# A change to a kernel

A Trainium2 kernel in Tile for eight cores. Each change is traced through the code before it is run; then its result is given, and at the end why.

## The inputs

From the reference program:

~~~python
D_MODEL = 1024
BATCH = 1
SEQ = 512
DEPTH = 1
CHUNK = 64
N_META = 16
META_PAD = CHUNK - N_META
Q_BLOCK = 128
FOX_HEADS = 8
FOX_HEAD_DIM = 64
FOX_WIDTH = FOX_HEADS * FOX_HEAD_DIM
GDN_HEADS = 8
GDN_HEAD_DIM = 64
GDN_WIDTH = GDN_HEADS * GDN_HEAD_DIM
GDN_CONV = 4
D_FF = 2816
FFN_CONV = 3
IN_SPLITS = (3 * FOX_WIDTH, FOX_HEADS, 3 * GDN_WIDTH, GDN_WIDTH, GDN_HEADS, GDN_HEADS, 2 * D_MODEL)
IN_WIDTH = 3 * FOX_WIDTH + FOX_HEADS + 4 * GDN_WIDTH + 2 * GDN_HEADS + 2 * D_MODEL
RMS_EPS = 1e-6
NEG_INF = -1e30
kernel_name = "hybrid_fox_gdn_convffn_meta"
_first_inputs = setup_float32
_narrow_inputs = setup_float32
~~~

The reference program's inputs, by name, type and shape, before any split over the cores:

~~~text
x: bfloat16 [1, 512, 1024]
meta_tokens: bfloat16 [16, 1024]
w_in: bfloat16 [1, 1024, 5656]
fgt_bias: bfloat16 [1, 8]
gdn_conv_w: bfloat16 [1, 4, 1536]
gdn_a_log: bfloat16 [1, 8]
gdn_dt_bias: bfloat16 [1, 8]
gdn_norm_w: bfloat16 [1, 64]
gate_bias: bfloat16 [1, 2048]
w_branch_fox: bfloat16 [1, 512, 1024]
w_branch_gdn: bfloat16 [1, 512, 1024]
w_out: bfloat16 [1, 1024, 1024]
norm_mix_w: bfloat16 [1, 1024]
norm_ffn_w: bfloat16 [1, 1024]
ffn_w_up: bfloat16 [1, 1024, 5632]
ffn_conv_w: bfloat16 [1, 3, 5632]
ffn_conv_b: bfloat16 [1, 5632]
ffn_w_down: bfloat16 [1, 2816, 1024]
norm_final_w: bfloat16 [1024]
~~~

## The kernel

This version passes the check below. Parts that the changes do not touch are left out, as marked.

~~~python
import numpy as np
import ml_dtypes
from concourse import mybir
import concourse.bass as bass
BF = mybir.dt.bfloat16
F = mybir.dt.float32
AF = mybir.ActivationFunctionType
OP = mybir.AluOpType
GROUPS = [list(range(8))]
EPS = 1e-6
NEG = -1e30
P = 106
NB = 5
T = P * NB
HALF = [(0, 3), (3, 2)]
KA = 6
LEVELS = (2, 4, 8, 16, 32, 64)
def input_shard_spec():
    return {}
def _consts():
    i = np.arange(128)
    p, f = i[:, None], i[None, :]
    ident = (p == f).astype(np.float32)
    blocks = [np.where(f > p, NEG, 0.0),
              np.where(f < p, NEG, 0.0),
              -(((p % 2 == 0) & (f == p + 1)).astype(np.float32))]
    for b in LEVELS:
        m = (((p // b) % 2 == 1) & (f // b == p // b - 1)).astype(np.float32)
        blocks.append(-m.T)
    eye = np.zeros((128, 192))
    eye[:64, 64:128] = np.eye(64)
    blocks.append(eye)
    cb = np.concatenate(blocks, 1).astype(ml_dtypes.bfloat16)
    triu = (p <= f).astype(np.float32)
    stril = (p > f).astype(np.float32)
    pair = (p % 64 == f % 64).astype(np.float32)
    cf = np.concatenate([triu, stril, pair], 1).astype(ml_dtypes.bfloat16)
    return ident.astype(ml_dtypes.bfloat16), cb, cf
def kernel(tc, ins, outs, dbg=None):
    nc = tc.nc
    out = outs[0]
    V, S, G, PE, SP = nc.vector, nc.scalar, nc.gpsimd, nc.tensor, nc.sync
# ... lines 43 to 45 left out
    cf_d = nc.inline_tensor(cf_np, name="cf_tab")
    pid = SP.partition_id()
    with tc.sbuf_pool(name="sb", bufs=1) as sb, tc.sbuf_pool(name="wk", bufs=2) as wk, \
            tc.psum_pool(name="pp", bufs=6) as pp, tc.psum_pool(name="pq", bufs=1) as pq:
        def ps(shape, dt=F, name="ps"):
            return pp.tile(shape, dt, tag="ps", name=name)
        def mm(o, l, r, start=True, stop=True):
            PE.matmul(o, l, r, start=start, stop=stop, skip_group_check=True)
        x = ins["x"][0]
        meta = ins["meta_tokens"]
        w_in = ins["w_in"][0]
        identb_t = sb.tile([128, 128], BF, name="identb")
        cb = sb.tile([128, cb_np.shape[1]], BF, name="cb")
        cfb = sb.tile([128, 384], BF, name="cfb")
        identf_t = sb.tile([128, 128], F, name="identf")
        cf = sb.tile([128, 384], F, name="cf")
        S.dma_start(out=identb_t[:], in_=ci_d[:, :])
        junkA = sb.tile([128, 1024], BF, name="junkA")
        wz = sb.tile([128, 128], BF, name="wz")
        V.memset(wz[:], 0.0)
        xt = [sb.tile([P, 1024], BF, name=f"xt{b}") for b in range(NB)]
        V.memset(xt[4][96:P, :], 0.0)
        SP.dma_start(out=xt[0][0:16], in_=meta[:, :])
        SP.dma_start(out=xt[0][16:P], in_=x[0:90, :])
        for b in range(1, NB):
            n = min(P, 528 - b * P)
            SP.dma_start(out=xt[b][0:n], in_=x[b * P - 16:b * P - 16 + n, :])
        prowm = sb.tile([8, 128], BF, name="prowm")
        S.dma_start(out=prowm[:], in_=ins["norm_mix_w"][0].rearrange("(k p) -> k p", p=128))
        prow = sb.tile([32, 192], BF, name="prow")
        V.memset(prow[:], 0.0)
        def wload(name, cols):
            n = sum(c[1] for c in cols)
            t = sb.tile([128, 8, n], BF, name=name)
            o = 0
            for off, c in cols:
                SP.dma_start(out=t[:, :, o:o + c], in_=w_in[:, bass.ds(off, c)].rearrange("(k p) c -> p k c", p=128))
                o += c
            return t
        w_gqk = wload("w_gqk", [(pid * 64 + 1544, 64), (pid * 64 + 1544 + 512, 64)])
        w_nat = wload("w_nat", [(pid + 3592, 1), (pid + 3600, 1), (pid + 1536, 1), (pid * 64 + 3080, 64), (pid * 64 + 1024, 64)])
        hs = sb.tile([128, 4], BF, name="hs")
        V.memset(hs[:], 0.0)
        SP.dma_start(out=prow[0:4, :].rearrange("t (i c) -> t i c", i=3), in_=ins["gdn_conv_w"][0].rearrange("t (i c) -> t i c", i=3)[:, :, bass.ds(pid * 64, 64)])
        w_vq = wload("w_vq", [(pid * 64 + 1544 + 1024, 64), (pid * 64, 64)])
        SP.dma_start(out=hs[:, 2:3], in_=ins["gdn_dt_bias"][:, bass.ds(pid, 1)].partition_broadcast(128))
        SP.dma_start(out=hs[:, 3:4], in_=ins["gdn_a_log"][:, bass.ds(pid, 1)].partition_broadcast(128))
        SP.dma_start(out=hs[:, 0:1], in_=ins["fgt_bias"][:, bass.ds(pid, 1)].partition_broadcast(128))
        SP.dma_start(out=cfb[:], in_=cf_d[:, :])
        SP.dma_start(out=cb[:], in_=cb_d[:, :])
        w_fk = wload("w_fk", [(pid * 64 + 512, 64)])
        nw = sb.tile([128, 64], BF, name="nw")
        SP.dma_start(out=nw[:], in_=ins["gdn_norm_w"][0:1, :].partition_broadcast(128))
        xown = sb.tile([66, 1024], BF, name="xown")
        SP.dma_start(out=xown[0:64], in_=x[bass.ds(pid * 64, 64), :])
        SP.dma_start(out=xown[64:66], in_=meta[14:16, :])
        SP.dma_start(out=prow[8:16, 0:128], in_=ins["norm_ffn_w"][0].rearrange("(k p) -> k p", p=128))
        SP.dma_start(out=prow[16:32, 0:128], in_=ins["gate_bias"][0].rearrange("(k p) -> k p", p=128))
        w_gate = [sb.tile([128, 8, 1024], BF, name=f"w_gate{i}", tag=f"big{i}") for i in range(2)]
        for i in range(2):
            for k in range(0, 8, 2):
                SP.dma_start(out=w_gate[i][:, k:k + 2], in_=w_in[k * 128:(k + 2) * 128, 3608 + 1024 * i:4632 + 1024 * i].rearrange("(k p) c -> p k c", p=128))
        w_br = []
        for nm in ("w_branch_fox", "w_branch_gdn"):
            t = sb.tile([128, 4, 1024], BF, name=nm)
            SP.dma_start(out=t[:], in_=ins[nm][0].rearrange("(p e) c -> p e c", e=4))
            w_br.append(t)
        w_o = sb.tile([128, 8, 1024], BF, name="w_o")
        for k in range(0, 8, 2):
            SP.dma_start(out=w_o[:, k:k + 2], in_=ins["w_out"][0][k * 128:(k + 2) * 128].rearrange("(k p) c -> p k c", p=128))
        w_up = [sb.tile([128, 8, 352], BF, name=f"w_up{g}") for g in range(2)]
        for g in range(2):
            for k in range(0, 8, 4):
                SP.dma_start(out=w_up[g][:, k:k + 4], in_=ins["ffn_w_up"][0][k * 128:(k + 4) * 128, bass.ds(pid * 352 + g * 2816, 352)].rearrange("(k p) c -> p k c", p=128))
        KR = [128, 128, 96]
        prow2 = sb.tile([24, 128], BF, name="prow2")
        V.memset(prow2[:], 0.0)
        fw, fb = ins["ffn_conv_w"][0], ins["ffn_conv_b"]
        for g in range(2):
            for k in range(3):
                r0 = g * 12 + k * 4
                SP.dma_start(out=prow2[r0:r0 + 3, 0:KR[k]], in_=fw[:, bass.ds(pid * 352 + g * 2816 + k * 128, KR[k])])
                SP.dma_start(out=prow2[r0 + 3:r0 + 4, 0:KR[k]], in_=fb[:, bass.ds(pid * 352 + g * 2816 + k * 128, KR[k])])
        w_dn = sb.tile([128, 3, 1024], BF, name="w_dn")
        SP.dma_start(out=w_dn[:, 0:2], in_=ins["ffn_w_down"][0][bass.ds(pid * 352, 256), :].rearrange("(k p) c -> p k c", p=128))
        SP.dma_start(out=w_dn[0:96, 2], in_=ins["ffn_w_down"][0][bass.ds(pid * 352 + 256, 96), :])
        wfb = sb.tile([128, 512], BF, name="wfb")
        nf = ins["norm_final_w"].rearrange("(c n) -> c n", c=2)
        for ch in range(2):
            SP.dma_start(out=wfb[ch * 64:(ch + 1) * 64], in_=nf[ch:ch + 1, :].partition_broadcast(64))
        identb = identb_t[:]
        foxm = cb[:, 0:128]
        maskT = cb[:, 128:256]
        m1T = cb[:, 256:384]
        mT = [cb[:, 384 + 128 * i:512 + 128 * i] for i in range(6)]
        esel = cb[0:64, 1152:1344]
        V.tensor_copy(identf_t[:], identb)
        identf = identf_t[:]
        triu = cf[:, 0:128]
        stril = cf[:, 128:256]
        pairm = cf[:, 256:384]
        onesf = sb.tile([128, 128], F, name="onesf")
        V.memset(onesf[:], 1.0)
        onesb = sb.tile([128, 1], BF, name="onesb")
        V.memset(onesb[:], 1.0)
        nhalf = sb.tile([128, 8], F, name="nhalf")
        V.memset(nhalf[:], -0.5)
        phalf = sb.tile([128, 8], F, name="phalf")
        V.memset(phalf[:], 0.5)
        cst = sb.tile([128, 4], F, name="cst")
        V.memset(cst[:, 1:2], 1.0)
        junkV = sb.tile([128, 1024], BF, name="junkV")
        hTa = [sb.tile([128, KA, n * P], BF, name=f"hTa{h}") for h, (b0, n) in enumerate(HALF)]
        hTb = [sb.tile([128, 8 - KA, n * P], BF, name=f"hTb{h}") for h, (b0, n) in enumerate(HALF)]
        def hTk(h, k):
            return hTa[h][:, k] if k < KA else hTb[h][:, k - KA]
        ss = [sb.tile([P, n], F, name=f"ss{h}") for h, (b0, n) in enumerate(HALF)]
        rstd = [sb.tile([P, n], F, name=f"rstd{h}") for h, (b0, n) in enumerate(HALF)]
        rbc = [sb.tile([128, n * P], F, name=f"rbc{h}") for h, (b0, n) in enumerate(HALF)]
        mixw_t = sb.tile([128, 8], F, name="mixw")
        mixw = mixw_t[:]
        def mixload():
            ptm = ps([128, 8], BF, "ptm")
            PE.transpose(ptm[:], prowm[:], identb[0:8, 0:8])
            V.tensor_copy(mixw_t[:], ptm[:])
        def blk(h, j):
            b = HALF[h][0] + j
            p = ps([128, KA, P], BF, "xT")
            p2 = ps([128, 8 - KA, P], BF, "xT2")
            for k in range(8):
                PE.transpose(p[:, k] if k < KA else p2[:, k - KA], xt[b][:, k * 128:(k + 1) * 128], identb[0:P, 0:P])
            V.tensor_tensor(hTa[h][:, :, j * P:(j + 1) * P], p[:, 0:KA], mixw[:, 0:KA].unsqueeze(2).to_broadcast([128, KA, P]), OP.mult)
            for k in range(KA, 8):
                S.activation(hTb[h][:, k - KA, j * P:(j + 1) * P], p2[:, k - KA], AF.Copy, scale=mixw[:, k:k + 1])
        def sqs(h, j):
            b = HALF[h][0] + j
            acc = ss[h][:, j:j + 1]
            if b % 2 == 0:
                S.activation(junkA[0:P, :], xt[b][:], AF.Square, accum_out=acc)
            else:
                V.tensor_tensor_reduce(junkV[0:P, :], xt[b][:], xt[b][:], 1.0, 0.0, OP.mult, OP.add, acc)
        def stat(h):
            n = HALF[h][1]
            V.tensor_scalar(ss[h][:], ss[h][:], 1.0 / 1024, EPS, OP.mult, OP.add)
            G.tensor_tensor(rstd[h][:], ss[h][:], nhalf[0:P, 0:n], OP.pow)
        def rbcs(h):
            n = HALF[h][1]
            pr = ps([128, n * P], F, "pr")
            for j in range(n):
                mm(pr[:, j * P:(j + 1) * P], rstd[h][:, j:j + 1].to_broadcast([P, 128]), identf[0:P, 0:P])
            S.copy(rbc[h][:], pr[:])
        def proj(w, h, M, lo=0):
            n = HALF[h][1] * P
            p = ps([128, n], F, "proj")
            for k in range(8):
                mm(p[lo:lo + M], w[:, k, :], hTk(h, k), start=k == 0, stop=k == 7)
            return p
        uqk = [sb.tile([128, 3 + n * P], BF, name=f"uqk{h}") for h, (b0, n) in enumerate(HALF)]
        uvq = [sb.tile([128, 3 + n * P], BF, name=f"uvq{h}") for h, (b0, n) in enumerate(HALF)]
        V.memset(uqk[0][:, 0:3], 0.0)
        V.memset(uvq[0][:, 0:3], 0.0)
        def evac(u, h, p):
            n = HALF[h][1] * P
            V.tensor_tensor(u[h][:, 3:3 + n], p[:], rbc[h][:], OP.mult)
            if h == 0:
                V.tensor_copy(u[1][:, 0:3], u[0][:, 3 * P:3 * P + 3])
        nall = sb.tile([P, NB, 131], F, name="nall")
        znat = nall[:, :, 3:67]
        vnat = sb.tile([P, NB, 64], BF, name="vnat")
        fba = nall
        def nat(h):
            b0, n = HALF[h]
            for j in range(n):
                b = b0 + j
                p = ps([P, 131], F, "nat")
                for k in range(8):
                    mm(p[:], hTk(h, k)[:, j * P:(j + 1) * P], w_nat[:, k, :], start=k == 0, stop=k == 7)
                V.tensor_scalar(nall[:, b], p[:], rstd[h][:, j:j + 1], None, OP.mult)
        hsf = sb.tile([128, 4], F, name="hsf")
        y = sb.tile([P, NB, 2], F, name="y")
        e1 = sb.tile([P, NB, 2], F, name="e1")
        A_ = sb.tile([128, 1], F, name="A_")
        beta = sb.tile([P, NB], F, name="beta")
        sp = sb.tile([P, NB, 2], F, name="sp")
        g = sb.tile([P, NB], F, name="g")
        spf = sb.tile([P, NB], F, name="spf")
        def soft():
            V.tensor_scalar(y[:, :, 0], fba[:, :, 2], hsf[0:P, 0:1], -1.0, OP.add, OP.mult)
            V.tensor_scalar(y[:, :, 1], fba[:, :, 1], hsf[0:P, 2:3], None, OP.add)
            S.activation(e1[:], y[:], AF.Abs)
            S.activation(e1[:], e1[:], AF.Exp, scale=-1.0)
            S.activation(A_[:], hsf[:, 3:4], AF.Exp)
            S.activation(beta[:], fba[:, :, 0], AF.Tanh, scale=0.5)
            S.activation(e1[:], e1[:], AF.Ln, bias=cst[0:P, 1:2])
        def soft1():
            V.scalar_tensor_tensor(sp[:], y[:], 0.0, e1[:], OP.max, OP.add)
            V.tensor_scalar(g[:], sp[:, :, 1], A_[0:P], -1.0, OP.mult, OP.mult)
            for h, (b0, n) in enumerate(HALF):
                V.tensor_tensor(gl_[h][:], stril[0:P, 0:P].unsqueeze(1).to_broadcast([P, n, P]),
                                g[:, b0:b0 + n].unsqueeze(2).to_broadcast([P, n, P]), OP.mult)
            G.tensor_scalar(beta[:], beta[:], 0.5, 0.5, OP.mult, OP.add)
            G.tensor_copy(spf[:], sp[:, :, 0])
        pgs = []
        def decay_mm():
            pg = ps([P, 2, NB], F, "pg")
            mm(pg[:, 0], triu[0:P, 0:P], g[:])
            mm(pg[:, 1], onesf[0:P, 0:P], g[:])
            pgs.append(pg)
        ge = sb.tile([P, 3, NB], F, name="ge")
        e = sb.tile([P, 3, NB], F, name="e")
        def decay():
            pg = pgs[0]
            V.tensor_copy(ge[:, 0], pg[:, 0])
            V.tensor_copy(ge[:, 2], pg[:, 1])
            V.tensor_tensor(ge[:, 1], ge[:, 2], ge[:, 0], OP.subtract)
            S.activation(e[:], ge[:], AF.Exp)
        DT = [sb.tile([P, n, P], F, name=f"DT{h}") for h, (b0, n) in enumerate(HALF)]
        gl_ = [sb.tile([P, n, P], F, name=f"gl{h}") for h, (b0, n) in enumerate(HALF)]
        def dts(h):
            b0, n = HALF[h]
            W = ps([P, n, P], F, "W")
            mm(W[:], identb[0:P, 0:P], maskT[0:P, 0:P].unsqueeze(1).to_broadcast([P, n, P]), True, False)
            for i in range(n):
                mm(W[:, i], gl_[h][:, i], triu[0:P, 0:P], False, i == n - 1)
            return lambda: S.activation(DT[h][:], W[:], AF.Exp)
        par = sb.tile([128, 8], F, name="par")
        cdq = [sb.tile([128, 128], BF, name=f"cdq{j}") for j in range(4)]
        cdv = [sb.tile([64, 64], BF, name=f"cdv{j}") for j in range(4)]
        def cwts():
            pt = ps([128, 2, 4], BF, "pt")
            PE.transpose(pt[:, 0], prow[0:4, 0:128], identb[0:4, 0:4])
            PE.transpose(pt[0:64, 1], prow[0:4, 128:192], identb[0:4, 0:4])
            V.tensor_copy(par[:, 0:4], pt[:, 0])
            V.tensor_copy(par[0:64, 4:8], pt[0:64, 1])
            for j in range(4):
                V.tensor_scalar(cdq[j][:], identb, par[:, j:j + 1], None, OP.mult)
            for j in range(4):
                S.activation(cdv[j][:], identb[0:64, 0:64], AF.Copy, scale=par[0:64, 4 + j:5 + j])
        kvT = [sb.tile([128, n * P], BF, name=f"kvT{h}") for h, (b0, n) in enumerate(HALF)]
        qT = [sb.tile([64, n * P], BF, name=f"qT{h}") for h, (b0, n) in enumerate(HALF)]
        sqk = [sb.tile([64, n * P], BF, name=f"sqk{h}") for h, (b0, n) in enumerate(HALF)]
        sqq = [sb.tile([64, n * P], BF, name=f"sqq{h}") for h, (b0, n) in enumerate(HALF)]
        def conv(h, kv):
# ... lines 289 to 301 left out
            th = wk.tile([128, 3 * P], F, name="th")
            def fin_():
                S.activation(th[0:M, 0:n], p[:], AF.Tanh, scale=0.5)
                V.scalar_tensor_tensor(d[:], th[0:M, 0:n], 1.0, p[:], OP.add, OP.mult)
                if kv:
                    V.tensor_tensor(sqk[h][:], d[0:64], d[0:64], OP.mult)
                else:
                    S.activation(sqq[h][:], d[0:64], AF.Square)
            return fin_
        zs = sb.tile([P, NB, 64], F, name="zs")
        nwf = sb.tile([128, 64], F, name="nwf")
        dd = [dict(), dict()]
        def gdn(h):
            b0, n = HALF[h]
            r = dd[h]
            def t_(shape, dt, name):
                return sb.tile(shape, dt, name=f"{name}_{h}")
            def ck(t, i):
                return t[:, i * P:(i + 1) * P]
            def bcm(m):
                return m[0:P, 0:P].unsqueeze(1).to_broadcast([P, n, P])
# ... lines 323 to 325 left out
            KK = ps([P, n, P], F, "KK")
# ... lines 327 to 335 left out
            NT = t_([P, n, P], BF, "NT")
# ... lines 337 to 341 left out
            U = wk.tile([P, n, P], BF, name=f"U{h}")
# ... lines 343 to 354 left out
            Tt = wk.tile([P, n, P], BF, name=f"T{h}")
# ... lines 356 to 359 left out
            for li in range(6):
# ... lines 361 to 363 left out
                X = wk.tile([P, n, P], BF, name=f"X{h}")
# ... lines 365 to 373 left out
                if not last:
# ... lines 375 to 378 left out
                    Tt = wk.tile([P, n, P], BF, name=f"T{h}")
                    S.copy(Tt[:], pT[:])
                Un = wk.tile([P, n, P], BF, name=f"U{h}")
                V.tensor_tensor(Un[:], pU[:], U[:], OP.add)
                U = Un
# ... lines 384 to 390 left out
                    def bce(i):
                        return ce[:, i].unsqueeze(2).to_broadcast([P, n, 64])
# ... lines 393 to 395 left out
                if li == 3:
                    KQ = ps([P, n, P], F, "KQ")
                    for i in range(n):
                        mm(KQ[:, i], ck(kvT[h], i)[0:64], ck(qT[h], i))
                    AT = t_([P, n, P], BF, "AT")
                    for i in range(n):
                        V.scalar_tensor_tensor(AT[:, i], KQ[:, i], c[:, i:i + 1], DT[h][:, i], OP.mult, OP.mult)
                if li == 4:
# ... lines 404 to 406 left out
                    qe = t_([P, n], F, "qe")
                    V.tensor_scalar(qe[:], css[:, 0:n], 64e-6, 64 * 4e-12, OP.mult, OP.add)
                yield
            pv = ps([P, n, 128], F, "pv")
# ... lines 411 to 415 left out
            vk = t_([P, n, 128], BF, "vk")
            S.copy(vk[:], pv[:])
            kcd = t_([64, n, P], BF, "kcd")
            V.tensor_copy(kcd[:], pk[:])
# ... lines 420 to 426 left out
            Bs = t_([64, n, 64], F, "Bs")
            S.copy(Bs[:], pB[:])
            MT = t_([64, n, 64], BF, "MT")
            for i in range(n):
                V.scalar_tensor_tensor(MT[:, i], identf[0:64, 0:64], e[0:64, 2, b0 + i:b0 + i + 1], pM[:, i], OP.mult, OP.add)
            r.update(U=U, rhs=rhs, AT=AT, qe=qe, Bs=Bs, kcd=kcd, MT=MT)
            yield
        onf = sb.tile([P, NB, 64], BF, name="onf")
        fk = sb.tile([128, T], BF, name="fk")
        nc8 = sb.tile([P, T], F, name="nc8")
        def slots(dst, src):
            pot = ps([64, T], BF, "pot")
            for b in range(NB):
                PE.transpose(pot[:, b * P:(b + 1) * P], src[:, b], identb[0:P, 0:P])
            V.tensor_copy(dst[:, :, 0:64], pot[:, 16:528].rearrange("p (s t) -> p s t", s=8))
            V.tensor_copy(dst[:, :, 64:66], pot[:, 14:16].unsqueeze(1).to_broadcast([64, 8, 2]))
        def a2a(dst, src):
            with tc.collective(replica_groups=GROUPS, shared_outs=[dst[:]], sems=1) as cc:
                inc = cc.remote_dma_broadcast_einops(dst[:], src[:], remote_sem=cc.sems[0], rearrange="R (d e) S f -> S (R d) e f", sizes={"e": 4})
                cc.wait_inc(cc.sems[0], inc, acquire=[dst[:]])
        osl = [sb.tile([64, 8, 66], BF, name=f"osl{i}") for i in range(2)]
        orc = [sb.tile([128, 4, 66], BF, name=f"orc{i}") for i in range(2)]
        pre = sb.tile([P, NB], F, name="pre")
        def fkp(h):
            b0, n = HALF[h]
            p = proj(w_fk, h, 64, 64)
            V.tensor_tensor(fk[64:128, b0 * P:(b0 + n) * P], p[64:128], rbc[h][64:128], OP.mult)
        def prefix():
            G.memset(pre[:, 0:1], 0.0)
            for b in range(4):
                G.tensor_tensor(pre[:, b + 1:b + 2], pre[:, b:b + 1], spf[:, b:b + 1], OP.add)
        def csum(h):
            b0, n = HALF[h]
            pc = ps([P, n, P], F, "pc")
            for i in range(n):
                mm(pc[:, i], spf[:, b0 + i:b0 + i + 1].to_broadcast([P, P]), triu[0:P, 0:P], True, False)
                mm(pc[:, i], pre[:, b0 + i:b0 + i + 1].to_broadcast([P, P]), onesf[0:P, 0:P], False, True)
            S.activation(nc8[:, b0 * P:(b0 + n) * P], pc[:].rearrange("p n t -> p (n t)"), AF.Copy, scale=8.0)
        def foxb(b):
            h = 0 if b < 3 else 1
            j = b - HALF[h][0]
            nk = (b + 1) * P
            lq = uvq[h][64:128, 3 + j * P:3 + (j + 1) * P]
            pieces = [(0, nk)] if nk <= 512 else [(0, 4 * P), (4 * P, P)]
            s2 = wk.tile([P, T], F, name="s2")
            mx = wk.tile([P, 2], F, name="mx")
            for pi, (k0, w) in enumerate(pieces):
                sp_ = pq.tile([128, 512], F, name="S_", tag="S_") if pi == 0 else ps([128, 512], F, "S_2")
# ... lines 475 to 483 left out
            pb = wk.tile([P, T], BF, name="pb")
            lsum = wk.tile([P, 1], F, name="lsum")
# ... lines 486 to 491 left out
            PT = wk.tile([P, NB, P], BF, name="PT")
# ... lines 493 to 499 left out
        def foxy():
            for q in range(2):
                py = ps([128, 4, 66], F, "pyf")
                for k in range(4):
                    for ee in range(4):
                        mm(py[:, k], w_br[0][:, ee, (q * 4 + k) * 128:(q * 4 + k + 1) * 128], orc[0][:, ee], ee == 0, ee == 3)
                V.scalar_tensor_tensor(mf[q][:], gth[0][:, q * 4:q * 4 + 4], 1.0, py[:], OP.add, OP.mult)
                yield
        mf = [sb.tile([128, 4, 66], F, name=f"mf{q}") for q in range(2)]
        gth = [sb.tile([128, 8, 66], F, name=f"gth{gi}") for gi in range(2)]
        parl = sb.tile([128, 32], F, name="parl")
        ffnw = parl[:, 8:16]
        gb = sb.tile([128, 16], F, name="gb")
        hTo = sb.tile([128, 8, 66], BF, name="hTo")
        def gates_pre():
            so_ = sb.tile([66, 1], F, name="sown")
            S.activation(junkA[0:66, :], xown[:], AF.Square, accum_out=so_[:])
            V.tensor_scalar(so_[:], so_[:], 1.0 / 1024, EPS, OP.mult, OP.add)
            G.tensor_tensor(so_[:], so_[:], nhalf[0:66, 0:1], OP.pow)
            V.tensor_scalar(nwf[:], nw[:], 0.5, None, OP.mult)
            zt = sb.tile([P, NB, 64], F, name="zt", tag="junkV")
            S.activation(zt[:], znat, AF.Tanh, scale=0.5)
            V.scalar_tensor_tensor(zs[:], zt[:], 1.0, znat, OP.add, OP.mult)
            G.tensor_tensor(zs[:], zs[:], nwf[0:P].unsqueeze(1).to_broadcast([P, NB, 64]), OP.mult)
            yield
            ptl = ps([128, 32], BF, "ptl")
            PE.transpose(ptl[:], prow[:, 0:128], identb[0:32, 0:32])
            V.tensor_copy(parl[:], ptl[:])
            xnf = sb.tile([66, 1024], F, name="xnf")
            V.tensor_scalar(xnf[:], xown[:], so_[:], None, OP.mult)
            V.tensor_scalar(gb[:], parl[:, 16:32], 0.5, None, OP.mult)
            yield
            for q in range(2):
                p = ps([128, 4, 66], F, "xoT")
                for k in range(4):
                    PE.transpose(p[:, k], xnf[:, (q * 4 + k) * 128:(q * 4 + k + 1) * 128], identf[0:66, 0:66])
                V.tensor_tensor(hTo[:, q * 4:q * 4 + 4], p[:], mixw[:, q * 4:q * 4 + 4].unsqueeze(2).to_broadcast([128, 4, 66]), OP.mult)
                yield
        def gates():
            for q in range(4):
                p = ps([128, 4, 66], F, "pgt")
                for k4 in range(4):
                    cc_ = q * 4 + k4
                    for k in range(8):
                        mm(p[:, k4], w_gate[cc_ // 8][:, k, (cc_ % 8) * 128:(cc_ % 8 + 1) * 128], hTo[:, k], k == 0, k == 7)
                    if k4 % 2 == 1:
                        yield
                for k4 in range(4):
                    cc_ = q * 4 + k4
                    S.activation(gth[cc_ // 8][:, cc_ % 8], p[:, k4], AF.Tanh, scale=0.5, bias=gb[:, cc_:cc_ + 1])
                yield
        def chain(*gs):
            for g_ in gs:
                yield from g_
# ... lines 554 to 561 left out
        def step(s):
            if id(s) in done:
                return
            try:
                next(s)
            except StopIteration:
                done.add(id(s))
        ET = mybir.EngineType
        with tc.manual_schedule(engines={ET.PE, ET.Activation, ET.DVE, ET.Pool}):
            pw_ = pq.tile([128, 512], F, name="pw_", tag="pw_")
            def warm(c):
                for i in range(c):
                    mm(pw_[:].rearrange("p (a b) -> p a b", a=4), wz[:], wz[:].unsqueeze(1).to_broadcast([128, 4, 128]), True, True)
            warm(7)
            mixload()
            blk(0, 0)
# ... lines 578 to 651 left out
            S0 = sb.tile([64, NB, 64], BF, name="Sst")
# ... lines 653 to 660 left out
            og = sb.tile([P, NB, 64], BF, name="og")
            for h, (b0, n) in enumerate(HALF):
# ... lines 663 to 669 left out
                vn = sb.tile([P, n, 64], BF, name=f"vn{h}")
# ... lines 671 to 673 left out
            for h, (b0, n) in enumerate(HALF):
# ... lines 675 to 683 left out
                qs = sb.tile([P, n, 64], F, name=f"qs{h}")
                o_ = sb.tile([P, n, 64], F, name=f"o_{h}")
                for i in range(n):
                    b = b0 + i
                    if b:
                        S.activation(qs[:, i], po1[:, i], AF.Copy, scale=e[:, 0, b:b + 1])
                    else:
                        V.memset(qs[:, i], 0.0)
                V.tensor_tensor(o_[:], po2[:], qs[:], OP.add)
                so = sb.tile([P, n], F, name=f"so{h}")
                for i in range(n):
                    S.activation(junkA[0:P, 0:64], o_[:, i], AF.Square, accum_out=so[:, i:i + 1])
                V.scalar_tensor_tensor(so[:], so[:], 1.0 / 64, r["qe"][:], OP.mult, OP.add)
                G.tensor_tensor(so[:], so[:], nhalf[0:P, 0:n], OP.pow)
                V.tensor_tensor(o_[:], o_[:], zs[:, b0:b0 + n], OP.mult)
                V.tensor_tensor(og[:, b0:b0 + n], o_[:], so[:].unsqueeze(2).to_broadcast([P, n, 64]), OP.mult)
                step(gt)
            for _ in range(60):
# ... lines 702 to 706 left out
        mr = [sb.tile([128, 4, 66], BF, name=f"mr{q}") for q in range(2)]
        for q in range(2):
# ... lines 709 to 712 left out
            mg = sb.tile([128, 4, 66], F, name=f"mg{q}")
            V.scalar_tensor_tensor(mg[:], gth[1][:, q * 4:q * 4 + 4], 1.0, py[:], OP.add, OP.mult)
            V.tensor_tensor(mr[q][:], mg[:], mf[q][:], OP.add)
        h1 = sb.tile([66, 1024], F, name="h1", tag="xnf")
        for c in range(2):
            p = ps([66, 512], F, "pw")
            for k in range(8):
                mm(p[:], mr[k // 4][:, k % 4], w_o[:, k, c * 512:(c + 1) * 512], k == 0, k == 7)
            V.scalar_tensor_tensor(h1[:, c * 512:(c + 1) * 512], p[:], 0.5, xown[:, c * 512:(c + 1) * 512], OP.mult, OP.add)
        s1 = sb.tile([66, 2], F, name="s1")
        S.activation(junkA[0:66, 0:512], h1[:, 0:512], AF.Square, accum_out=s1[:, 0:1])
        S.activation(junkA[0:66, 512:1024], h1[:, 512:1024], AF.Square, accum_out=s1[:, 1:2])
        r1 = sb.tile([66, 1], F, name="r1")
        V.tensor_tensor(r1[:], s1[:, 0:1], s1[:, 1:2], OP.add)
        V.tensor_scalar(r1[:], r1[:], 1.0 / 1024, EPS, OP.mult, OP.add)
        r2 = sb.tile([66, 1], F, name="r2")
        G.tensor_tensor(r2[:], r1[:], nhalf[0:66, 0:1], OP.pow)
        h2 = sb.tile([66, 1024], BF, name="h2", tag="xt2")
        V.tensor_scalar(h2[:], h1[:], r2[:], None, OP.mult)
        ph = ps([128, 8, 66], BF, "ph")
        for k in range(8):
            PE.transpose(ph[:, k], h2[:, k * 128:(k + 1) * 128], identb[0:66, 0:66])
        h2s = sb.tile([128, 8, 66], BF, name="h2s")
        V.tensor_tensor(h2s[:], ph[:], ffnw.unsqueeze(2).to_broadcast([128, 8, 66]), OP.mult)
        h2f = sb.tile([128, 8, 514], BF, name="h2f", tag="big0")
        V.tensor_copy(h2f[:, :, 0:2], h2s[:, :, 64:66])
        with tc.collective(replica_groups=GROUPS, shared_outs=[h2f[:]], sems=1) as cc:
            inc = cc.remote_dma_broadcast_einops(h2f[:, :, 2:514], h2s[:, :, 0:64], remote_sem=cc.sems[0], repeat="R p k f -> S p k (R f)")
            cc.wait_inc(cc.sems[0], inc, acquire=[h2f[:]])
        h1h = sb.tile([64, 1024], BF, name="h1h", tag="xt0")
        h1l = sb.tile([64, 1024], BF, name="h1l", tag="xt1")
        S.copy(h1h[:], h1[0:64])
        V.tensor_tensor(h1l[:], h1[0:64], h1h[:], OP.subtract)
        pt2 = ps([128, 32], BF, "pt2")
        PE.transpose(pt2[:, 0:24], prow2[:], identb[0:24, 0:24])
        par2 = sb.tile([128, 24], F, name="par2")
        V.tensor_copy(par2[:], pt2[:, 0:24])
        actT = [sb.tile([128, 512], BF, name=f"actT{k}") for k in range(3)]
        for k in range(3):
            R_ = KR[k]
            for hf in range(2):
                cv = []
                for gi in range(2):
                    p = ps([R_, 258], F, "pu")
                    for kk in range(8):
                        mm(p[:], w_up[gi][:, kk, k * 128:k * 128 + R_], h2f[:, kk, hf * 256:hf * 256 + 258], kk == 0, kk == 7)
                    pc0 = gi * 12 + k * 4
                    a0 = wk.tile([128, 256], F, name=f"a0{gi}", tag=("s2","a01")[gi])
                    S.activation(a0[0:R_], p[:, 2:258], AF.Identity, scale=par2[0:R_, pc0 + 2:pc0 + 3], bias=par2[0:R_, pc0 + 3:pc0 + 4])
                    V.scalar_tensor_tensor(a0[0:R_], p[:, 1:257], par2[0:R_, pc0 + 1:pc0 + 2], a0[0:R_], OP.mult, OP.add)
                    V.scalar_tensor_tensor(a0[0:R_], p[:, 0:256], par2[0:R_, pc0:pc0 + 1], a0[0:R_], OP.mult, OP.add)
                    cv.append(a0)
                th = wk.tile([128, 256], F, name="thf", tag="th")
                S.activation(th[0:R_], cv[0][0:R_], AF.Tanh, scale=0.5)
                V.scalar_tensor_tensor(th[0:R_], th[0:R_], 1.0, cv[0][0:R_], OP.add, OP.mult)
                G.tensor_tensor(actT[k][0:R_, hf * 256:(hf + 1) * 256], th[0:R_], cv[1][0:R_], OP.mult)
        rec = sb.tile([128, 8, 512], BF, name="rec", tag="big1")
        for ch in range(2):
            part = sb.tile([128, 4, 512], BF, name=f"part{ch}", tag=("w_branch_fox","w_branch_gdn")[ch])
            for b in range(4):
                p = ps([128, 512], F, "pd")
                for k in range(3):
                    l = actT[k][0:KR[k], b::4]
                    mm(p[:], l, w_dn[0:KR[k], k, ch * 512:(ch + 1) * 512], k == 0, k == 2)
                if b % 2 == 0:
                    S.activation(part[:, b], p[:], AF.Copy, scale=0.5)
                else:
                    V.tensor_scalar(part[:, b], p[:], 0.5, None, OP.mult)
            with tc.collective(replica_groups=GROUPS, shared_outs=[rec[ch * 64:(ch + 1) * 64]], sems=1) as cc:
                inc = cc.remote_dma_broadcast_einops(rec[ch * 64:(ch + 1) * 64], part[:], remote_sem=cc.sems[0], rearrange="R (S i) b c -> S (i b) R c")
                cc.wait_inc(cc.sems[0], inc, acquire=[rec[ch * 64:(ch + 1) * 64]])
        tot = ps([128, 512], F, "tot")
        for ch in range(2):
            sel = esel[:, 64 - 64 * ch:192 - 64 * ch]
            mm(tot[:], sel, h1h[:, ch * 512:(ch + 1) * 512], ch == 0, False)
            mm(tot[:], sel, h1l[:, ch * 512:(ch + 1) * 512], False, False)
        for r in range(8):
            mm(tot[:], identb, rec[:, r], False, r == 7)
        sf = sb.tile([128, 1], F, name="sf")
        S.activation(junkA[:, 0:512], tot[:], AF.Square, accum_out=sf[:])
        pf2 = ps([128, 1], F, "pf2")
        mm(pf2[:], pairm, sf[:])
        rf = sb.tile([128, 1], F, name="rf")
        V.tensor_scalar(rf[:], pf2[:], 1.0 / 1024, EPS, OP.mult, OP.add)
        rf2 = sb.tile([128, 1], F, name="rf2")
        G.tensor_tensor(rf2[:], rf[:], nhalf[:, 0:1], OP.pow)
        fin = sb.tile([128, 512], BF, name="fin")
        V.scalar_tensor_tensor(fin[:], tot[:], rf2[:], wfb[:], OP.mult, OP.mult)
        ev = sb.tile([128, 8, 512], BF, name="ev", tag="big0")
        with tc.collective(replica_groups=GROUPS, shared_outs=[ev[:]], sems=1) as cc:
            inc = cc.remote_dma_broadcast_einops(ev[:], fin[:], remote_sem=cc.sems[0], repeat="R p f -> S p R f")
            cc.wait_inc(cc.sems[0], inc, acquire=[ev[:]])
        for ch in range(2):
            SP.dma_start(out=out[0].rearrange("(r t) (c n) -> c t r n", t=64, c=2)[ch], in_=ev[ch * 64:(ch + 1) * 64])
        if dbg is not None:
            dbg(locals())
~~~

## The check

Each version is built for the chip and then run in the instruction-level simulator with its race detector on. The run must end, and the outputs must be finite and agree with the reference within bounds. A version can fail by a data race, a semaphore race, a deadlock, NaN or inf, wrong values, a read of memory that it has not written, or a refusal by the build. The simulator fills memory that was never written with NaN and refuses most reads of bytes that still belong to an earlier tile. Tile gives a tile its slot at its first write; tiles of one tag take their slots in the order in which the code first writes them, while other ready work may be reordered; a deadlock over slots is found when the kernel is built. The race detector takes semaphore waits and drains, with what follows from them, as order. Queue order serves between TensorE's matmuls and transposes, except in the row-tile case below; on another engine it does not order a compute instruction's write after an earlier compute instruction's read, whatever the distance. It also counts as data races, when nothing orders them, two engines on one PSUM bank and 32-partition quadrant, reads included; two matmuls from different row tiles of one tiling mode into one bank and quadrant; and two Pool instructions in which different Q7 cores both read or both write the same 16 partitions, the cores being counted from each operand's start partition. A wait on an engine's compute instruction covers its earlier compute instructions. Most reads of SBUF or PSUM bytes last written under another tensor's name are refused, padding included.

## Change 1, to the kernel above

~~~diff
--- before.py
+++ after.py
@@ -27,14 +27,15 @@
     for b in LEVELS:
         m = (((p // b) % 2 == 1) & (f // b == p // b - 1)).astype(np.float32)
         blocks.append(-m.T)
-    eye = np.zeros((128, 192))
-    eye[:64, 64:128] = np.eye(64)
+    eye = np.zeros((128, 224))
+    eye[0:32, 96:128] = np.eye(32)
+    eye[32:64, 96:128] = np.eye(32)
     blocks.append(eye)
     cb = np.concatenate(blocks, 1).astype(ml_dtypes.bfloat16)
     triu = (p <= f).astype(np.float32)
     stril = (p > f).astype(np.float32)
-    pair = (p % 64 == f % 64).astype(np.float32)
-    cf = np.concatenate([triu, stril, pair], 1).astype(ml_dtypes.bfloat16)
+    quad = (p % 32 == f % 32).astype(np.float32)
+    cf = np.concatenate([triu, stril, quad], 1).astype(ml_dtypes.bfloat16)
     return ident.astype(ml_dtypes.bfloat16), cb, cf
 def kernel(tc, ins, outs, dbg=None):
     nc = tc.nc
@@ -97,22 +98,23 @@
         nw = sb.tile([128, 64], BF, name="nw")
         SP.dma_start(out=nw[:], in_=ins["gdn_norm_w"][0:1, :].partition_broadcast(128))
         xown = sb.tile([66, 1024], BF, name="xown")
-        SP.dma_start(out=xown[0:64], in_=x[bass.ds(pid * 64, 64), :])
+        for hf in range(2):
+            SP.dma_start(out=xown[hf * 32:hf * 32 + 32], in_=x[bass.ds(pid * 32 + hf * 256, 32), :])
         SP.dma_start(out=xown[64:66], in_=meta[14:16, :])
         SP.dma_start(out=prow[8:16, 0:128], in_=ins["norm_ffn_w"][0].rearrange("(k p) -> k p", p=128))
         SP.dma_start(out=prow[16:32, 0:128], in_=ins["gate_bias"][0].rearrange("(k p) -> k p", p=128))
-        w_gate = [sb.tile([128, 8, 1024], BF, name=f"w_gate{i}", tag=f"big{i}") for i in range(2)]
+        w_gate = [[sb.tile([128, 4, 1024], BF, name=f"w_gate{i}{kh}", tag=f"big{2 * i + kh}") for kh in range(2)] for i in range(2)]
         for i in range(2):
             for k in range(0, 8, 2):
-                SP.dma_start(out=w_gate[i][:, k:k + 2], in_=w_in[k * 128:(k + 2) * 128, 3608 + 1024 * i:4632 + 1024 * i].rearrange("(k p) c -> p k c", p=128))
+                SP.dma_start(out=w_gate[i][k // 4][:, k % 4:k % 4 + 2], in_=w_in[k * 128:(k + 2) * 128, 3608 + 1024 * i:4632 + 1024 * i].rearrange("(k p) c -> p k c", p=128))
         w_br = []
         for nm in ("w_branch_fox", "w_branch_gdn"):
             t = sb.tile([128, 4, 1024], BF, name=nm)
             SP.dma_start(out=t[:], in_=ins[nm][0].rearrange("(p e) c -> p e c", e=4))
             w_br.append(t)
-        w_o = sb.tile([128, 8, 1024], BF, name="w_o")
+        w_o = [sb.tile([128, 4, 1024], BF, name=f"w_o{kh}") for kh in range(2)]
         for k in range(0, 8, 2):
-            SP.dma_start(out=w_o[:, k:k + 2], in_=ins["w_out"][0][k * 128:(k + 2) * 128].rearrange("(k p) c -> p k c", p=128))
+            SP.dma_start(out=w_o[k // 4][:, k % 4:k % 4 + 2], in_=ins["w_out"][0][k * 128:(k + 2) * 128].rearrange("(k p) c -> p k c", p=128))
         w_up = [sb.tile([128, 8, 352], BF, name=f"w_up{g}") for g in range(2)]
         for g in range(2):
             for k in range(0, 8, 4):
@@ -129,21 +131,21 @@
         w_dn = sb.tile([128, 3, 1024], BF, name="w_dn")
         SP.dma_start(out=w_dn[:, 0:2], in_=ins["ffn_w_down"][0][bass.ds(pid * 352, 256), :].rearrange("(k p) c -> p k c", p=128))
         SP.dma_start(out=w_dn[0:96, 2], in_=ins["ffn_w_down"][0][bass.ds(pid * 352 + 256, 96), :])
-        wfb = sb.tile([128, 512], BF, name="wfb")
-        nf = ins["norm_final_w"].rearrange("(c n) -> c n", c=2)
-        for ch in range(2):
-            SP.dma_start(out=wfb[ch * 64:(ch + 1) * 64], in_=nf[ch:ch + 1, :].partition_broadcast(64))
+        wfb = sb.tile([128, 256], BF, name="wfb")
+        nf = ins["norm_final_w"].rearrange("(c n) -> c n", c=4)
+        for q in range(4):
+            SP.dma_start(out=wfb[q * 32:(q + 1) * 32], in_=nf[q:q + 1, :].partition_broadcast(32))
         identb = identb_t[:]
         foxm = cb[:, 0:128]
         maskT = cb[:, 128:256]
         m1T = cb[:, 256:384]
         mT = [cb[:, 384 + 128 * i:512 + 128 * i] for i in range(6)]
-        esel = cb[0:64, 1152:1344]
+        esel = cb[0:64, 1152:1376]
         V.tensor_copy(identf_t[:], identb)
         identf = identf_t[:]
         triu = cf[:, 0:128]
         stril = cf[:, 128:256]
-        pairm = cf[:, 256:384]
+        quadm = cf[:, 256:384]
         onesf = sb.tile([128, 128], F, name="onesf")
         V.memset(onesf[:], 1.0)
         onesb = sb.tile([128, 1], BF, name="onesb")
@@ -438,7 +440,7 @@
             pot = ps([64, T], BF, "pot")
             for b in range(NB):
                 PE.transpose(pot[:, b * P:(b + 1) * P], src[:, b], identb[0:P, 0:P])
-            V.tensor_copy(dst[:, :, 0:64], pot[:, 16:528].rearrange("p (s t) -> p s t", s=8))
+            V.tensor_copy(dst[:, :, 0:64].rearrange("p s (h t) -> p h s t", h=2), pot[:, 16:528].rearrange("p (h s t) -> p h s t", h=2, s=8))
             V.tensor_copy(dst[:, :, 64:66], pot[:, 14:16].unsqueeze(1).to_broadcast([64, 8, 2]))
         def a2a(dst, src):
             with tc.collective(replica_groups=GROUPS, shared_outs=[dst[:]], sems=1) as cc:
@@ -541,7 +543,7 @@
                 for k4 in range(4):
                     cc_ = q * 4 + k4
                     for k in range(8):
-                        mm(p[:, k4], w_gate[cc_ // 8][:, k, (cc_ % 8) * 128:(cc_ % 8 + 1) * 128], hTo[:, k], k == 0, k == 7)
+                        mm(p[:, k4], w_gate[cc_ // 8][k // 4][:, k % 4, (cc_ % 8) * 128:(cc_ % 8 + 1) * 128], hTo[:, k], k == 0, k == 7)
                     if k4 % 2 == 1:
                         yield
                 for k4 in range(4):
@@ -717,7 +719,7 @@
         for c in range(2):
             p = ps([66, 512], F, "pw")
             for k in range(8):
-                mm(p[:], mr[k // 4][:, k % 4], w_o[:, k, c * 512:(c + 1) * 512], k == 0, k == 7)
+                mm(p[:], mr[k // 4][:, k % 4], w_o[k // 4][:, k % 4, c * 512:(c + 1) * 512], k == 0, k == 7)
             V.scalar_tensor_tensor(h1[:, c * 512:(c + 1) * 512], p[:], 0.5, xown[:, c * 512:(c + 1) * 512], OP.mult, OP.add)
         s1 = sb.tile([66, 2], F, name="s1")
         S.activation(junkA[0:66, 0:512], h1[:, 0:512], AF.Square, accum_out=s1[:, 0:1])
@@ -734,75 +736,104 @@
             PE.transpose(ph[:, k], h2[:, k * 128:(k + 1) * 128], identb[0:66, 0:66])
         h2s = sb.tile([128, 8, 66], BF, name="h2s")
         V.tensor_tensor(h2s[:], ph[:], ffnw.unsqueeze(2).to_broadcast([128, 8, 66]), OP.mult)
-        h2f = sb.tile([128, 8, 514], BF, name="h2f", tag="big0")
-        V.tensor_copy(h2f[:, :, 0:2], h2s[:, :, 64:66])
-        with tc.collective(replica_groups=GROUPS, shared_outs=[h2f[:]], sems=1) as cc:
-            inc = cc.remote_dma_broadcast_einops(h2f[:, :, 2:514], h2s[:, :, 0:64], remote_sem=cc.sems[0], repeat="R p k f -> S p k (R f)")
-            cc.wait_inc(cc.sems[0], inc, acquire=[h2f[:]])
-        h1h = sb.tile([64, 1024], BF, name="h1h", tag="xt0")
-        h1l = sb.tile([64, 1024], BF, name="h1l", tag="xt1")
-        S.copy(h1h[:], h1[0:64])
-        V.tensor_tensor(h1l[:], h1[0:64], h1h[:], OP.subtract)
-        pt2 = ps([128, 32], BF, "pt2")
-        PE.transpose(pt2[:, 0:24], prow2[:], identb[0:24, 0:24])
-        par2 = sb.tile([128, 24], F, name="par2")
-        V.tensor_copy(par2[:], pt2[:, 0:24])
-        actT = [sb.tile([128, 512], BF, name=f"actT{k}") for k in range(3)]
-        for k in range(3):
-            R_ = KR[k]
+        h2f = [sb.tile([128, 8, 258], BF, name=f"h2f{hf}", tag=f"big{hf}") for hf in range(2)]
+        rec = [sb.tile([128, 8, 256], BF, name=f"rec{hf}", tag=f"big{2 + hf}") for hf in range(2)]
+        ev = [sb.tile([128, 8, 256], BF, name=f"ev{hf}", tag=f"w_o{hf}") for hf in range(2)]
+        V.tensor_copy(h2f[0][:, :, 0:2], h2s[:, :, 64:66])
+        with tc.collective(replica_groups=GROUPS, shared_outs=[t[:] for t in h2f + rec + ev], sems=6) as cc, \
+                tc.manual_schedule(engines={ET.PE, ET.Activation, ET.DVE, ET.Pool}):
             for hf in range(2):
+                dst = h2f[hf][:, :, 2:258]
+                inc = cc.remote_dma_broadcast_einops(dst, h2s[:, :, hf * 32:hf * 32 + 32], remote_sem=cc.sems[hf], repeat="R p k f -> S p k (R f)")
+                cc.wait_inc(cc.sems[hf], inc, acquire=[h2f[hf][:]])
+            h1h = sb.tile([64, 1024], BF, name="h1h", tag="xt0")
+            h1l = sb.tile([64, 1024], BF, name="h1l", tag="xt1")
+            S.copy(h1h[:], h1[0:64])
+            V.tensor_tensor(h1l[:], h1[0:64], h1h[:], OP.subtract)
+            pt2 = ps([128, 32], BF, "pt2")
+            PE.transpose(pt2[:, 0:24], prow2[:], identb[0:24, 0:24])
+            par2 = sb.tile([128, 24], F, name="par2")
+            V.tensor_copy(par2[:], pt2[:, 0:24])
+            tot = pq.tile([128, 2, 256], F, name="tot", tag="S_")
+            for src in (h1h, h1l):
+                for hf in range(2):
+                    lo = hf * 32
+                    for q in range(4):
+                        mm(tot[:, hf], esel[lo:lo + 32, 96 - 32 * q:224 - 32 * q], src[lo:lo + 32, q * 256:(q + 1) * 256], src is h1h and q == 0, False)
+            warm(2)
+            actT = [[sb.tile([128, 256], BF, name=f"actT{k}{hf}") for hf in range(2)] for k in range(3)]
+            def up(k, hf):
+                R_ = KR[k]
                 cv = []
                 for gi in range(2):
                     p = ps([R_, 258], F, "pu")
                     for kk in range(8):
-                        mm(p[:], w_up[gi][:, kk, k * 128:k * 128 + R_], h2f[:, kk, hf * 256:hf * 256 + 258], kk == 0, kk == 7)
+                        mm(p[:], w_up[gi][:, kk, k * 128:k * 128 + R_], h2f[hf][:, kk], kk == 0, kk == 7)
                     pc0 = gi * 12 + k * 4
-                    a0 = wk.tile([128, 256], F, name=f"a0{gi}", tag=("s2","a01")[gi])
+                    a0 = wk.tile([128, 256], F, name=f"a0{gi}", tag=("s2", "a01")[gi])
                     S.activation(a0[0:R_], p[:, 2:258], AF.Identity, scale=par2[0:R_, pc0 + 2:pc0 + 3], bias=par2[0:R_, pc0 + 3:pc0 + 4])
                     V.scalar_tensor_tensor(a0[0:R_], p[:, 1:257], par2[0:R_, pc0 + 1:pc0 + 2], a0[0:R_], OP.mult, OP.add)
                     V.scalar_tensor_tensor(a0[0:R_], p[:, 0:256], par2[0:R_, pc0:pc0 + 1], a0[0:R_], OP.mult, OP.add)
                     cv.append(a0)
-                th = wk.tile([128, 256], F, name="thf", tag="th")
-                S.activation(th[0:R_], cv[0][0:R_], AF.Tanh, scale=0.5)
+                    if gi == 0:
+                        th = wk.tile([128, 256], F, name="thf", tag="th")
+                        S.activation(th[0:R_], a0[0:R_], AF.Tanh, scale=0.5)
                 V.scalar_tensor_tensor(th[0:R_], th[0:R_], 1.0, cv[0][0:R_], OP.add, OP.mult)
-                G.tensor_tensor(actT[k][0:R_, hf * 256:(hf + 1) * 256], th[0:R_], cv[1][0:R_], OP.mult)
-        rec = sb.tile([128, 8, 512], BF, name="rec", tag="big1")
-        for ch in range(2):
-            part = sb.tile([128, 4, 512], BF, name=f"part{ch}", tag=("w_branch_fox","w_branch_gdn")[ch])
-            for b in range(4):
-                p = ps([128, 512], F, "pd")
-                for k in range(3):
-                    l = actT[k][0:KR[k], b::4]
-                    mm(p[:], l, w_dn[0:KR[k], k, ch * 512:(ch + 1) * 512], k == 0, k == 2)
-                if b % 2 == 0:
-                    S.activation(part[:, b], p[:], AF.Copy, scale=0.5)
-                else:
-                    V.tensor_scalar(part[:, b], p[:], 0.5, None, OP.mult)
-            with tc.collective(replica_groups=GROUPS, shared_outs=[rec[ch * 64:(ch + 1) * 64]], sems=1) as cc:
-                inc = cc.remote_dma_broadcast_einops(rec[ch * 64:(ch + 1) * 64], part[:], remote_sem=cc.sems[0], rearrange="R (S i) b c -> S (i b) R c")
-                cc.wait_inc(cc.sems[0], inc, acquire=[rec[ch * 64:(ch + 1) * 64]])
-        tot = ps([128, 512], F, "tot")
-        for ch in range(2):
-            sel = esel[:, 64 - 64 * ch:192 - 64 * ch]
-            mm(tot[:], sel, h1h[:, ch * 512:(ch + 1) * 512], ch == 0, False)
-            mm(tot[:], sel, h1l[:, ch * 512:(ch + 1) * 512], False, False)
-        for r in range(8):
-            mm(tot[:], identb, rec[:, r], False, r == 7)
-        sf = sb.tile([128, 1], F, name="sf")
-        S.activation(junkA[:, 0:512], tot[:], AF.Square, accum_out=sf[:])
-        pf2 = ps([128, 1], F, "pf2")
-        mm(pf2[:], pairm, sf[:])
-        rf = sb.tile([128, 1], F, name="rf")
-        V.tensor_scalar(rf[:], pf2[:], 1.0 / 1024, EPS, OP.mult, OP.add)
-        rf2 = sb.tile([128, 1], F, name="rf2")
-        G.tensor_tensor(rf2[:], rf[:], nhalf[:, 0:1], OP.pow)
-        fin = sb.tile([128, 512], BF, name="fin")
-        V.scalar_tensor_tensor(fin[:], tot[:], rf2[:], wfb[:], OP.mult, OP.mult)
-        ev = sb.tile([128, 8, 512], BF, name="ev", tag="big0")
-        with tc.collective(replica_groups=GROUPS, shared_outs=[ev[:]], sems=1) as cc:
-            inc = cc.remote_dma_broadcast_einops(ev[:], fin[:], remote_sem=cc.sems[0], repeat="R p f -> S p R f")
-            cc.wait_inc(cc.sems[0], inc, acquire=[ev[:]])
-        for ch in range(2):
-            SP.dma_start(out=out[0].rearrange("(r t) (c n) -> c t r n", t=64, c=2)[ch], in_=ev[ch * 64:(ch + 1) * 64])
+                o4 = actT[k][hf][0:R_].rearrange("p (b r i) -> p r b i", b=2, r=8)
+                G.tensor_tensor(o4, th[0:R_].rearrange("p (r b i) -> p r b i", b=2, r=8), cv[1][0:R_].rearrange("p (r b i) -> p r b i", b=2, r=8), OP.mult)
+            part = [sb.tile([128, 4, 2, 256], BF, name=f"part{hf}", tag=("w_branch_fox", "w_branch_gdn")[hf]) for hf in range(2)]
+            def down(hf, mid=None):
+                pd = {}
+                for ks in ((0, 1), (2,)):
+                    for b in range(2):
+                        for ch in range(2):
+                            if (b, ch) not in pd:
+                                pd[b, ch] = ps([128, 512], F, "pd")
+                            p = pd[b, ch]
+                            for k in ks:
+                                l = actT[k][hf][0:KR[k], b * 128:(b + 1) * 128]
+                                mm(p[:], l, w_dn[0:KR[k], k, ch * 512:(ch + 1) * 512], k == 0, k == 2)
+                            if 2 in ks:
+                                dst = part[hf][:, 2 * ch:2 * ch + 2, b]
+                                src = p[:].rearrange("p (q c) -> p q c", q=2)
+                                if ch == 0 or hf == 0:
+                                    S.activation(dst, src, AF.Copy, scale=0.5)
+                                else:
+                                    V.tensor_scalar(dst, src, 0.5, None, OP.mult)
+                    if mid is not None:
+                        mid()
+                        mid = None
+                inc = cc.remote_dma_broadcast_einops(rec[hf][:], part[hf][:].rearrange("p q b c -> p (q b) c"), remote_sem=cc.sems[2 + hf], rearrange="R (S i) j c -> S (j i) R c", sizes={"i": 16})
+                cc.wait_inc(cc.sems[2 + hf], inc, acquire=[rec[hf][:]])
+            sf = [sb.tile([128, 1], F, name=f"sf{hf}") for hf in range(2)]
+            def total(hf):
+                for r in range(8):
+                    mm(tot[:, hf], identb, rec[hf][:, r], False, r == 7)
+                S.activation(junkA[:, 0:256], tot[:, hf], AF.Square, accum_out=sf[hf][:])
+            def final(hf):
+                pf2 = ps([128, 1], F, "pf2")
+                mm(pf2[:], quadm, sf[hf][:])
+                rf = sb.tile([128, 1], F, name=f"rf{hf}")
+                V.tensor_scalar(rf[:], pf2[:], 1.0 / 1024, EPS, OP.mult, OP.add)
+                rf2 = sb.tile([128, 1], F, name=f"rf2{hf}")
+                G.tensor_tensor(rf2[:], rf[:], nhalf[:, 0:1], OP.pow)
+                fin = sb.tile([128, 256], BF, name=f"fin{hf}")
+                V.scalar_tensor_tensor(fin[:], tot[:, hf], rf2[:], wfb[:], OP.mult, OP.mult)
+                inc = cc.remote_dma_broadcast_einops(ev[hf][:], fin[:], remote_sem=cc.sems[4 + hf], repeat="R p f -> S p R f")
+                cc.wait_inc(cc.sems[4 + hf], inc, acquire=[ev[hf][:]])
+                for q in range(4):
+                    o = out[0].rearrange("(h r t) (q c) -> h q t r c", h=2, t=32, q=4)[hf, q]
+                    (SP, S)[hf * (q % 2)].dma_start(out=o, in_=ev[hf][q * 32:(q + 1) * 32])
+            for k in range(3):
+                up(k, 0)
+            V.tensor_copy(h2f[1][:, :, 0:2], h2f[0][:, :, 256:258])
+            up(0, 1)
+            down(0)
+            up(1, 1)
+            up(2, 1)
+            total(0)
+            down(1, lambda: final(0))
+            total(1)
+            final(1)
         if dbg is not None:
             dbg(locals())
~~~

### Trace

1. Hunks, in order.
- `_consts`: the selector block grows from 192 to 224 columns, with two 32-row identities at columns 96:128. `pair` becomes `quad` (mod 32).
- `xown`: two 32-row loads, tokens `pid*32` and `pid*32+256`.
- `w_gate` becomes four [128,4,1024] tiles (tags big0 to big3). `w_o` becomes two tiles.
- `wfb` becomes [128,256] in four 32-partition pieces. `esel` is 224 wide.
- `slots`: one 4-D copy. `gates` and the `pw` matmuls get the new indices.
- Tail: `h2f`, `rec`, `ev` are split by half under one collective with 6 semaphores and a manual schedule. `tot` moves to `pq` tag `S_` as [128,2,256]. `up`, `down`, `total`, `final` are new, along with two `warm` matmuls and output DMAs on SP and S.

2. Space. Four `w_gate` tiles of 4*1024*2 = 8192 bytes equal the old two of 16384. `w_o` is also unchanged in total. `h2f` halves take 8*258*2 = 4128 bytes in 8192-byte slots, and `rec` and `ev` halves take 4096. `cb` grows by 64 bytes while `wfb` shrinks by 512. `part` is 4*2*256*2 = 4096 bytes in an 8192-byte tag. Growth is negligible.

3. Do the token orders agree? `slots` copies column 16 + h*256 + s*32 + t to slot s, position h*32+t. `xown` row hf*32+t is token pid*32 + hf*256 + t. They match. The broadcast of `h2s[:, :, hf*32:hf*32+32]` with `(R f)` gives token R*32+f of that half in columns 2:258. Consistent.

4. Halo columns. `h2f[0][:, :, 0:2]` is written from `h2s[:, :, 64:66]`. `h2f[1][:, :, 0:2]` is written by `V.tensor_copy(h2f[1][:, :, 0:2], h2f[0][:, :, 256:258])`, after three `up(k, 0)` and before `up(0, 1)`. Columns 256 and 257 are tokens 254 and 255, which half 1 needs, so every halo byte has a writer under its own name before its first read.

5. The `down` permutation. `o4` puts token r*32+b*16+i at column b*128+r*16+i. So `pd[b,ch]` partition r*16+i holds it, and `part[p, q, b, c]` keeps q = 2*ch + 0 or 1. The rearrange `R (S i) j c -> S (j i) R c` with i=16 sends partition S*16+i, j=q*2+b, to destination partition q*32+b*16+i on core S. Partition q*32+t is thus token t, channel quarter q, as `wfb` and `quadm` expect. The `rec` shape of 8 sources by 256 fits.

6. PSUM slots. `down` holds four `pd` tiles out of six `ps` slots, and `mid` adds `pf2`, making five. `up` tiles are read out before then. `tot` takes the only `S_` slot, whose earlier `S_` tiles belong to `foxb`, finished before the tail. `warm(2)` writes `pw_` in its own bank. No slot cycle shows.

7. Does `total` race with readers? `S.activation(junkA[:, 0:256], tot[:, hf], ...)` and `fin` read the bank that `total(1)` later writes. Tile serializes same-bank pairs of different engines, so those accesses are ordered.

8. The residual matmuls. The loop is src (h1h, h1l), then hf (0, 1), then q (0..3). The call is `mm(tot[:, hf], esel[lo:lo+32, 96 - 32 * q:224 - 32 * q], src[lo:lo+32, ...], src is h1h and q == 0, False)`, with lo = 0 or 32. For q=0 the selector columns are 96:224, so the identity is at output partitions 0:32. For q=3 they are 0:128, identity at 96:128. Values are placed correctly, width is 128, and both operands start on the same partition.

9. Which bank do they write? `tot` is 2*256*4 = 2048 bytes, exactly one bank. M is 128, so every matmul writes all four quadrants. Are hf=0 and hf=1 in the same row tile? K is 32, and operands start at partition 0 for hf=0 and 32 for hf=1. The Trainium skill's tensor engine page takes the row tile from the operands' start partition, so these are row tiles 0 and 32 of the same mode.

10. What orders them? Trip 4 (h1h, hf=0, q=3) is followed directly by trip 5 (h1h, hf=1, q=0), both on TensorE. Their inputs `h1h` and `cb` are ready together, and trip 5 needs no new wait. Trip 8 to trip 9 brings a wait on V for `h1l`, but V's write of `h1l` depends only on `h1` and `h1h`, not on any of these matmuls. Queue order does not serve across row tiles of one mode, and the Trainium skill's PSUM page says that two writes from different row tiles into one bank and quadrant can raise a collision, with software bound to synchronise them. Tile gives TensorE pairs queue order only. No line stands between trips 4 and 5, so they conflict in all four quadrants on every schedule.

11. In the old code `sel` used `esel[:, ...]` with 64 rows and `h1h[:, ...]` from partition 0, one row tile throughout. The pair in step 10 is new.

12. Start flags in the same bank. Trip 1 sets start for `tot[:, 0]`, and trip 5 sets start for `tot[:, 1]`. The Trainium skill's PSUM page makes that clear the bits of the whole 2 KiB bank, including `tot[:, 0]`. Trip 9 (h1l, hf=0, q=0, start False) then overwrites columns 0:256 on all 128 partitions, so h1h's contribution for half 0 is lost. Only the low part of the residual remains there. This would make finite but wrong outputs for the first 256 tokens.

13. Other new operands. `actT` on Pool is SBUF only, `identb` against `rec` uses all 128 rows, and the `S` output DMAs read `ev[1]` after its acquire. Nothing else stands out. The left-out lines do not bear on this.

14. Weighing. Two faults are certain in the printed lines: the unordered row tiles writing one bank (step 10), and the cleared accumulation bits (step 12). The race is met at trip 5, during the run with the detector on. The value error appears only from trip 9 and is judged at the output comparison. The forecast is a data race on the `tot` bank, with wrong values behind it.

Verdict before the run: it fails with a data race (chance of passing: 3 in 100).

### Result

The version failed with a data race.

~~~text
concourse.bass_interp.WorkerRaceCondition: Worker process crashed during simulation: 1 (exit code 1), 2 (exit code 1), 3 (exit code 1), 4 (exit code 1), 5 (exit code 1), 6 (exit code 1), 7 (exit code 1), 8 (exit code 1)
Worker 1 raised bass_rust.PsumBankConflict: PSUM bank conflict (core 0): PE WRITE(tot_1509) and the earlier PE WRITE(tot_1509) both use PSUM bank 7, partitions 0-31, and nothing orders them: the earlier instruction is PE instruction #1242 and engine PE is only synchronized with PE instructions through #1216. PSUM collision: two Tensor Engine matmuls from different row tiles (stationary operands at SBUF partitions 0 and 32, tiling mode 32x128) write the same PSUM bank quadrant (partitions 0-127 and 0-127) without ordering. The PE array runs different row tiles of one tiling mode concurrently; o [cut]
Prior Instruction I-1513 :  PE Matmult out=[dt.float32@tot_1509_set:[[512, 128], [1, 256]]] in=[dt.bfloat16@h1h_1501_set+768:[[1024, 32], [1, 256]], dt.bfloat16@cb_109_set+1152:[[1376, 32], [1, 128]]] start_tensor_calc=False stop_tensor_calc=False tile_size=(32, 128) tile_position=(0, 0) ldweights=False  layer=timed_kernel
Current Instruction I-1514 :  PE Matmult out=[dt.float32@tot_1509_set+256:[[512, 128], [1, 256]]] in=[dt.bfloat16@h1h_1501_set+32768:[[1024, 32], [1, 256]], dt.bfloat16@cb_109_set+45280:[[1376, 32], [1, 128]]] start_tensor_calc=True stop_tensor_calc=False tile_size=(32, 128) tile_position=(32, 0) ldweights=False  layer=timed_kernel
Prior Instruction Traceback:
File "kernel.py", line 762, in kernel
mm(tot[:, hf], esel[lo:lo + 32, 96 - 32 * q:224 - 32 * q], src[lo:lo + 32, q * 256:(q + 1) * 256], src is h1h and q == 0, False)
File "kernel.py", line 54, in mm
PE.matmul(o, l, r, start=start, stop=stop, skip_group_check=True)
~~~

## Trying a fix

Steps 9 and 10 found it: I-1513 and I-1514 use row tiles 0 and 32 and write `tot_1509` in bank 7, while PE is synchronized only through #1216. Step 12's cleared bits would follow. A repair needs one row tile for all residual matmuls and one start for the bank.

~~~diff
--- before.py
+++ after.py
@@ -28,7 +28,7 @@
         m = (((p // b) % 2 == 1) & (f // b == p // b - 1)).astype(np.float32)
         blocks.append(-m.T)
-    eye = np.zeros((128, 224))
+    eye = np.zeros((128, 352))
     eye[0:32, 96:128] = np.eye(32)
-    eye[32:64, 96:128] = np.eye(32)
+    eye[32:64, 224:256] = np.eye(32)
     blocks.append(eye)
     cb = np.concatenate(blocks, 1).astype(ml_dtypes.bfloat16)
@@ -141,5 +141,5 @@
         m1T = cb[:, 256:384]
         mT = [cb[:, 384 + 128 * i:512 + 128 * i] for i in range(6)]
-        esel = cb[0:64, 1152:1376]
+        esel = cb[0:64, 1152:1504]
         V.tensor_copy(identf_t[:], identb)
         identf = identf_t[:]
@@ -756,9 +756,10 @@
             V.tensor_copy(par2[:], pt2[:, 0:24])
             tot = pq.tile([128, 2, 256], F, name="tot", tag="S_")
+            mm(tot[:].rearrange("p h c -> p (h c)"), wz[0:64, :], h1h[:, 0:512], True, False)
             for src in (h1h, h1l):
                 for hf in range(2):
-                    lo = hf * 32
                     for q in range(4):
-                        mm(tot[:, hf], esel[lo:lo + 32, 96 - 32 * q:224 - 32 * q], src[lo:lo + 32, q * 256:(q + 1) * 256], src is h1h and q == 0, False)
+                        c0 = 96 + 128 * hf - 32 * q
+                        mm(tot[:, hf], esel[:, c0:c0 + 128], src[:, q * 256:(q + 1) * 256], False, False)
             warm(2)
             actT = [[sb.tile([128, 256], BF, name=f"actT{k}{hf}") for hf in range(2)] for k in range(3)]
~~~

Every residual matmul now starts at partition 0 with 64 rows. Half 0 windows span table columns 0:224 and half 1 windows 128:352, so each sees only its own identity. One zero matmul starts all 512 columns, and nothing clears them later. `cb` grows by 320 bytes against the first kernel while `wfb` shrinks by 512, so space should hold. The remaining risk is a fault in the split collective tail that the first stop hid. Chance of passing: 85 in 100.

The patched version passed the check.

The run confirms that with 64-row operands from partition 0 the detector raises no conflict and the values agree; the patched version was not run on a chip. The patch cures the fault and keeps the change, giving up the 32-row operands for a wider table and one more matmul. "A repair needs one row tile" is too strong: one half in another bank would also remove the shared bank. No run tested the start-flag hunk alone.

## Why change 1 failed

The rule is on the Trainium skill's PSUM page: matmuls from different row tiles must not access one bank and quadrant at the same time, and software has to order them. By the check, queue order does not do that. Before the change every residual matmul began at partition 0.

The hazard is real on the chip: the page reports error 1004 for such pairs at four or more fp32 columns, and these write 256.

The trace in hindsight. The forecast of a data race was right. Steps 8 to 10 decided it and hold. Step 6 rests in part on left-out lines, since `foxb` and its calls are only partly printed.

Step 12's second fault was never run alone. By the skill's rule its reasoning stands. The patched version lacks that fault: one matmul with `wz` as the stationary operand writes zeros over all 512 columns with start True, and every residual matmul then has start False.

To carry over. When a change gives matmuls row slices at different start partitions, check whether they write the same PSUM bank and quadrant with nothing but the queue between them, because TensorE queue order does not order different row tiles of one tiling mode. Check too that no matmul carries start while another group in the same bank and quadrant still has to accumulate.
